# A change to a kernel

A Trainium2 kernel in Tile. Each change is traced through the code before it is run; then its result is given, and at the end why.

## The inputs

From the reference program:

~~~python
D_MODEL = 1024
BATCH = 1
SEQ = 2048
DEPTH = 1
DEC_BATCH = 1
DEC_SEQ = 64
PAST_LEN = 4096
CHUNK = 64
QBLK = 128
SB_HEADS = 8
SB_HEAD_DIM = 128
SB_WIDTH = SB_HEADS * SB_HEAD_DIM
POOL_WINDOWS = (2, 4, 8, 16)
POOL_GROUPS = len(POOL_WINDOWS)
POOL_WIDTH = D_MODEL
POOL_GROUP_DIM = POOL_WIDTH // POOL_GROUPS
POOL_BUF = max(POOL_WINDOWS) - 1
IN_COLS = 4 * SB_WIDTH + 2 * POOL_WIDTH + 2 * D_MODEL
EPS = 1e-6
kernel_name = "stickbreak_pool_gated_hybrid_step"
_drawn_inputs = setup_inputs
def setup_inputs(seed: int = 0) -> dict:
    key = jax.random.key(seed)
    ks = jax.random.split(key, 13)
    f = jnp.float32
    nrm = lambda k, s, sc: jax.random.normal(k, s, f) * sc
    return {
        "x_prompt": nrm(ks[0], (BATCH, SEQ, D_MODEL), 1.0),
        "x_sample": nrm(ks[1], (DEC_BATCH, DEC_SEQ, D_MODEL), 1.0),
        "cache_k": nrm(ks[2], (DEPTH, DEC_BATCH, PAST_LEN, SB_HEADS, SB_HEAD_DIM), 1.0),
        "cache_v": nrm(ks[3], (DEPTH, DEC_BATCH, PAST_LEN, SB_HEADS, SB_HEAD_DIM), 1.0),
        "state_pool": nrm(ks[4], (DEPTH, DEC_BATCH, POOL_BUF, POOL_WIDTH), 1.0),
        "norm_g": 1.0 + nrm(ks[5], (DEPTH, D_MODEL), 0.05),
        "w_in": nrm(ks[6], (DEPTH, D_MODEL, IN_COLS), D_MODEL ** -0.5),
        "w_pool": nrm(ks[7], (DEPTH, POOL_GROUPS, POOL_GROUP_DIM, POOL_GROUP_DIM), POOL_GROUP_DIM ** -0.5),
        "pool_scale": 1.0 + nrm(ks[8], (DEPTH, POOL_WIDTH), 0.1),
        "w_br_a": nrm(ks[9], (DEPTH, SB_WIDTH, D_MODEL), SB_WIDTH ** -0.5),
        "w_br_b": nrm(ks[10], (DEPTH, POOL_WIDTH, D_MODEL), POOL_WIDTH ** -0.5),
        "w_out": nrm(ks[11], (DEPTH, D_MODEL, D_MODEL), D_MODEL ** -0.5),
        "final_g": 1.0 + nrm(ks[12], (D_MODEL,), 0.05),
    }
def setup_inputs(seed=0):
    import zlib
    import numpy as np
    out = dict(_drawn_inputs(seed))
    spreads = {}
    factors = {'cache_k': 5.235}
    for name, (base, spread) in spreads.items():
        noise = np.random.default_rng([zlib.crc32(name.encode()), seed]).standard_normal(out[name].shape)
        drawn = base * np.exp(spread * noise) if base else spread * noise
        out[name] = __import__('jax').numpy.asarray(drawn.astype(out[name].dtype))
    for name, factor in factors.items():
        out[name] = (out[name] * factor).astype(out[name].dtype)
    return out
~~~

## The kernel

This version passes the check below. Parts that the changes do not touch are left out, as marked.

~~~python
from contextlib import ExitStack
import concourse.bass as bass
import concourse.tile as tile
from concourse import bass_utils, mybir
from concourse.masks import make_identity
from concourse._compat import with_exitstack
F32 = mybir.dt.float32
F32R = mybir.dt.float32r
AF = mybir.ActivationFunctionType
ALU = mybir.AluOpType
PSUM = bass.MemoryType.PSUM
DRAM = bass.MemoryType.DRAM
P = 128
D = 1024
# ... lines 15 to 17 left out
SEQ = 2048
DEC = 64
PAST = 4096
RA = SEQ // 2 + DEC
RB = SEQ // 2
R = SEQ + DEC
WINDOWS = (2, 4, 8, 16)
BUF = 15
EPS = 1e-6
# ... lines 27 to 33 left out
NR = 352
WFORMS = ("b11", "b21", "t2", "t1", "t3", "b22", "t4")
# ... lines 36 to 42 left out
):
    nc = tc.nc
    xp, xs = x_prompt[0], x_sample[0]
    yp, ys = y_prompt[0], y_sample[0]
# ... lines 47 to 50 left out
    dram = ctx.enter_context(tc.tile_pool(name="dram", bufs=1, space=DRAM))
# ... lines 52 to 56 left out
    m_d = dram.tile([D, R], F32, name="m_d")
    tw_d = dram.tile([3, 4, D // 2, D // 2], F32, name="tw_d")
# ... lines 59 to 63 left out
    def split(hi, lo, src, eng=None):
        if eng == "v":
            nc.vector.tensor_copy(hi, src)
        else:
            nc.scalar.copy(hi, src)
        (nc.gpsimd if eng == "g" else nc.vector).tensor_tensor(lo, src, hi.bitcast(F32), op=ALU.subtract)
    def rsqrt_of_mean(out, ss, tmp):
        v = tmp[0]
        nc.vector.tensor_scalar(v, ss, 1.0 / D, EPS, op0=ALU.mult, op1=ALU.add)
        nc.scalar.activation(tmp[1], v, AF.Sqrt)
        nc.vector.reciprocal(out, tmp[1])
        nc.vector.tensor_tensor(tmp[1], out, out, op=ALU.mult)
        nc.vector.tensor_tensor(tmp[1], tmp[1], v, op=ALU.mult)
        nc.vector.tensor_scalar(tmp[1], tmp[1], -0.5, 1.5, op0=ALU.mult, op1=ALU.add)
        nc.vector.tensor_tensor(out, out, tmp[1], op=ALU.mult)
# ... lines 79 to 84 left out
    waiting = []
    def mm_ns(n):
        return max(107.0, n * 0.4167)
    def defer(delay, fn):
        waiting.append((clock[0] + delay, fn))
# ... lines 90 to 116 left out
    with ExitStack() as front:
        pool = front.enter_context(tc.tile_pool(name="front", bufs=1, side="left"))
        psum = front.enter_context(tc.tile_pool(name="fpsum", bufs=2, space=PSUM))
        sidex = ExitStack()
        side = sidex.enter_context(tc.tile_pool(name="side", bufs=1, side="right"))
        attx = ExitStack()
        attp = attx.enter_context(tc.tile_pool(name="attp", bufs=1, side="right"))
# ... lines 124 to 139 left out
        def square_sum(c, b, m, xt):
            jk = attp.tile([P, 528], F32, name="jk", tag="be", bufs=8)
            acc = pool.tile([P, 1], F32, name="acc", tag="acc", bufs=4)
            nc.scalar.activation(jk[0:m, 0:512], xt[0:m, 0:512], AF.Square,
                                 accum_out=ss[0:m, c:c + 1] if b == 0 else acc[0:m])
# ... lines 145 to 148 left out
        def load_x(half, i, b, t):
            src, m = row_tile(half, i)
            nc.sync.dma_start(t[0:m, 0:512], src[:, b * 512:(b + 1) * 512])
            return m
        def norm_gain():
            g = []
            for b in range(2):
                g.append(attp.tile([P, 528], F32, name="g_bc", tag="be", bufs=8))
# ... lines 157 to 177 left out
        def prepare_x0(i0, i1):
            for i in range(i0, i1):
                m = DEC if i == 8 else P
                if 4 <= i < 8:
                    both = attp.tile([P, 2, 512], F32, name="xt2", tag="v", bufs=4)
                for b in range(2):
                    if i < 4:
                        xt = attp.tile([P, 512], F32, name="xt", tag=("khi", "klo")[b], bufs=4)
                    elif i < 8:
                        xt = both[:, b]
                    else:
                        xt = stage("xt")
# ... lines 190 to 202 left out
        def stats1():
            for i in range(8):
                for b in range(2):
                    xt = stage("xs")
# ... lines 207 to 210 left out
        def build_h1(i0, i1):
            gain = norm_gain()
            for i in range(i0, i1):
                for b in range(2):
                    xt = attp.tile([P, 528], F32, name="xb", tag="be", bufs=8)
# ... lines 216 to 218 left out
        def load_w(src, kts, width, eng=None):
# ... lines 220 to 223 left out
            for k in range(0, kts, step):
                raw = pool.tile([P, step, width], F32, name="raw", tag="raw", bufs=3)
# ... lines 226 to 228 left out
        def proj(groups, slabs, eng=None):
            ws = [load_w(win[:, col:col + P], KT, P, eng) for col, _ in slabs]
            for g, (c0, n) in enumerate(groups):
                for (whi, wlo), (_, evac) in zip(ws, slabs):
                    ps = psum.tile([P, 512], F32, name="pj")
# ... lines 234 to 258 left out
        def pool_group(half, gi):
            w = WINDOWS[gi]
            groups = groups_of(half)
            parts, gates = {}, {}
            wraw = pool.tile([P, 2, 256], F32, name="wraw", tag="raw", bufs=3)
# ... lines 264 to 267 left out
            def pooled(hi, lo, t0, n, ext, start):
                cur, width = ext, 1
                while width < w:
                    nxt = side.tile([P, 528], F32, name=f"s{2 * width}")
# ... lines 272 to 284 left out
            def evac_u(s):
                c = gi * 2 + s
                def evac(g, c0, n, ps):
# ... lines 288 to 291 left out
                    last = g == len(groups) - 1
# ... lines 293 to 309 left out
                    if s == 1:
                        for t in range(2):
                            row, r0 = (gi * 2 + t) * P, half * RA + c0
                            gates[t, g] = attp.tile([P, 528], F32, name="gbl", tag="be", bufs=8)
# ... lines 314 to 389 left out
        def head_proj(half, hd, fine=False):
# ... lines 391 to 446 left out
            def evac_g(g, c0, n, ps):
# ... lines 448 to 454 left out
                nc.vector.tensor_tensor(t, ps[:, 0:npr], t, op=ALU.mult)
                if npr < n:
                    t = side.tile([P, P], F32, name="gsm", tag="sgs", bufs=2)
                    nc.scalar.activation(t[:, 0:DEC], ps[:, npr:n], AF.Sigmoid)
                    nc.vector.tensor_tensor(t[:, 0:DEC], ps[:, npr:n], t[:, 0:DEC], op=ALU.mult)
                    nc.sync.dma_start(sg_d[hd], t[:, 0:DEC])
            if fine:
                yield from proj(FINE_B if half else FINE_A, [(OFF_K + col, evac_k), (OFF_V + col, evac_v)], "g")
            else:
                yield from proj(groups, [(OFF_K + col, evac_k)])
                yield from proj(groups, [(OFF_V + col, evac_v)])
            yield from proj(groups, [(OFF_Q + col, evac_q)])
            yield from proj(groups, [(OFF_GA + col, evac_g)])
            heads[half, hd] = out
        def strictly_causal(t, fill):
            nc.gpsimd.affine_select(out=t, in_=t, compare_op=ALU.is_gt, fill=fill, base=0,
                                    pattern=[[-1, P]], channel_multiplier=1)
        def weights_of_block(z, off, carry, diag=False, be=None):
            if be is None:
                be = attp.tile([P, 528], F32, name="be", tag="be", bufs=8)
# ... lines 475 to 477 left out
            if carry is None:
# ... lines 479 to 485 left out
            nc.vector.tensor_tensor_scan(rev, rev, rev, 1.0, op0=ALU.mult, op1=ALU.bypass)
            nxt = attp.tile([P, 1], F32, name="carry", tag="carry", bufs=10)
            nc.gpsimd.tensor_copy(nxt, om[:, off:off + 1])
            nc.vector.tensor_tensor(be[:, off:512], be[:, off:512], om[:, off + 1:513], op=ALU.mult)
            return be, nxt
# ... lines 491 to 493 left out
        class Stream:
            def __init__(self, half):
# ... lines 496 to 501 left out
                self.split = {}
# ... lines 503 to 506 left out
            def scores(self, n):
# ... lines 508 to 510 left out
                for cc in range(2 * self.half - 1, -1, -1):
                    if cc in out["k"]:
                        continue
                    for kind, chunk in (("k", kchunk), ("v", vchunk)):
                        raw = attp.tile([P, 512], F32, name=f"{kind}back", tag=f"{kind}raw", bufs=2)
                        nc.sync.dma_start(raw, kvd[kind, hd, cc])
                        out[kind][cc] = chunk()
                        split(*out[kind][cc], raw, "g")
# ... lines 519 to 523 left out
                qs = slice(i * P, (i + 1) * P)
# ... lines 525 to 530 left out
            def transposes(self, n):
# ... lines 532 to 537 left out
                ahi, alo = self.split[n] = split_weights()
                s = slice(i0 * P, 512)
                split(ahi[:, s], alo[:, s], tr[:, s])
                return 109.0 * (4 - i0)
            def products(self, n):
                hd, qb, c, j = self.units[n]
                vhi, vlo = heads[self.half, hd]["v"][c]
                ahi, alo = self.split.pop(n)
                first, last = c == qb and j == 0, c == 0 and j == 3
                if first:
                    self.acc = psum.tile([P, 512], F32, name="att")
                s = slice(j * P if c == qb else 0, 512)
                js = slice(j * P, (j + 1) * P)
                nc.tensor.matmul(self.acc[:, s], vhi[:, js], ahi[:, s], start=first, stop=False)
                nc.tensor.matmul(self.acc[:, s], vlo[:, js], ahi[:, s], start=False, stop=False)
                nc.tensor.matmul(self.acc[:, s], vhi[:, js], alo[:, s], start=False, stop=last)
                if last:
                    o = outgoing("ao")
                    nc.scalar.copy(o, self.acc)
                    nc.gpsimd.tensor_tensor(o, o, heads[self.half, hd]["g"][qb][:, 0:512], op=ALU.mult)
                    r0 = self.half * RA + (qb - 2 * self.half) * 512
                    nc.sync.dma_start(aT_d[hd * P:(hd + 1) * P, r0:r0 + 512], o)
                return 3 * mm_ns(512 - s.start)
            def steps(self, hd):
                end = len(self.units)
                while self.n < end + 5 and (hd is None or (self.n < end and self.units[self.n][0] == hd)):
                    n = self.n
                    self.n += 1
                    if n < end:
                        yield self.scores(n)
                    if 0 <= n - 4 < end:
                        yield self.transposes(n - 4)
                    if 0 <= n - 5 < end:
                        yield self.products(n - 5)
        def sample_stream():
# ... lines 573 to 576 left out
            def keys(n):
                hp, c = units[n]
                hs = slice(2 * hp, 2 * hp + 2)
                ks = [kchunk(), kchunk()]
                if c == NEW:
# ... lines 582 to 588 left out
                    q2 = [attp.tile([P, 2, P], F32R, name=nm, bufs=1) for nm in ("q2", "q2h")]
                    nc.gpsimd.memset(q2[1].bitcast(F32), 0.0)
                    for hh in range(2):
                        cs = slice(hh * DEC, (hh + 1) * DEC)
                        cl = slice(P - DEC - hh * DEC, P - hh * DEC)
                        split(q2[0][:, hh, cs], q2[0][:, hh, cl], t[:, 0, hh, :], "v")
                        nc.vector.tensor_copy(q2[1][:, hh, cs], t[:, 0, hh, :])
                        split(ks[hh][0][:, 0:DEC], ks[hh][1][:, 0:DEC], t[:, 1, hh, :], "v")
                    qs[hp] = q2
                    st[n] = ks
                    yield 1.0
                    return
                raws = []
                for e in range(2):
                    raw = attp.tile([P, 2, 2 * P], F32, name="kraw", bufs=2)
                    r0 = c * 512 + e * 256
                    nc.sync.dma_start(raw, ck[r0:r0 + 256, hs, :].rearrange("(j p) h d -> p j (h d)", p=P))
                    raws.append(raw)
                for hh in range(2):
# ... lines 608 to 611 left out
                    split(ks[hh][0], ks[hh][1], tr)
                    yield 436.0
                st[n] = ks
            def scores(n):
                hp, c = units[n]
                hs = slice(2 * hp, 2 * hp + 2)
# ... lines 618 to 622 left out
                be = attp.tile([P, 528], F32, name="be", tag="be", bufs=8)
                for hh in range(2):
# ... lines 625 to 630 left out
                    own = slice(hh * DEC, (hh + 1) * DEC)
                    nc.scalar.copy(be[own, off:512], z[P - DEC - hh * DEC:P - hh * DEC, off:512])
                    nc.vector.tensor_tensor(be[own, off:512], z[own, off:512], be[own, off:512], op=ALU.add)
                be, carry[0] = weights_of_block(be, off, None if new else carry[0], be=be)
                vs = []
                for e in range(1 if new else 2):
                    raw = attp.tile([P, 2, 2 * P], F32, name="vraw", bufs=2)
                    v = attp.tile([P, 2, 2, 2, P], F32R, name="v2", tag="v", bufs=4)
                    rv = raw.rearrange("p j (h d) -> p j h d", h=2)
                    if new:
                        for hh in range(2):
                            nc.sync.dma_start(raw[0:DEC, 0, hh * P:(hh + 1) * P], sv_d[2 * hp + hh])
                        split(v[0:DEC, 0, :, 0, :], v[0:DEC, 0, :, 1, :], rv[0:DEC, 0])
                    else:
                        r0 = c * 512 + e * 256
                        nc.sync.dma_start(raw, cv[r0:r0 + 256, hs, :].rearrange("(j p) h d -> p j (h d)", p=P))
                        split(v[:, :, :, 0, :], v[:, :, :, 1, :], rv)
                    vs.append(v)
                st[n] = (be, off, vs)
                return 4 * mm_ns(m) + (107 if new else 0)
            def transposes(n):
# ... lines 652 to 659 left out
                split(a[0:m, 0:nt, :, 0, :], a[0:m, 0:nt, :, 1, :],
# ... lines 661 to 663 left out
            def products(n):
                hp, c = units[n]
                a, vs, m, nt = st.pop(n)
                if c == NEW:
                    accs[0] = psum.tile([P, 512], F32, name="att")
                acc = accs[0]
                for j in range(nt):
                    for hh in range(2):
                        nc.tensor.matmul(acc[:, hh * 256:(hh + 1) * 256],
# ... lines 673 to 675 left out
                if c == 0:
                    parts = []
                    for hh in range(2):
                        o = side.tile([P, P], F32, name="as", tag="sgs", bufs=2)
                        nc.scalar.copy(o, acc[:, hh * 256:hh * 256 + P])
                        nc.vector.tensor_tensor(o, acc[:, hh * 256 + P:(hh + 1) * 256], o, op=ALU.add)
                        parts.append(o)
                    def done():
# ... lines 684 to 687 left out
                        nc.vector.tensor_tensor(o2[:, 0:P], tr[:, 0:P], gs[hp].rearrange("p h q -> p (h q)"),
                                                op=ALU.mult)
                        for hh in range(2):
                            k = 2 * hp + hh
                            nc.sync.dma_start(aT_d[k * P:(k + 1) * P, 1024:RA], o2[:, hh * DEC:(hh + 1) * DEC])
                        return 109.0
                    defer(3000, done)
                return nt * 2 * mm_ns(256)
            end = len(units)
            for n in range(-1, end + 2):
                if n + 1 < end:
                    yield from keys(n + 1)
                if 0 <= n < end:
                    yield scores(n)
                if 0 <= n - 1 < end:
                    yield transposes(n - 1)
                if 0 <= n - 2 < end:
                    yield products(n - 2)
        SAMPLE_NS = 32 * 3070.0 + 4 * 1500.0
        def heads_phase(half, first):
            att = Stream(half)
            pns = 4 * slab_ns(half)
            run((first, pns))
# ... lines 711 to 714 left out
                    load_state()
            settle(True)
            return chain(att.steps(H - 1), att.steps(None)), att.head_ns(H - 1) + 6000.0
        fine_ns = 2 * 24 * mm_ns(256)
        first = head_proj(0, 0, True)
        prepare_x0(0, 2)
        run((build_h0(0, 2), 1.0))
        run((take(first, 1.0), 1.0))
        for i0, i1 in ((2, 4), (4, 6), (6, 9)):
            prepare_x0(i0, i1)
        for i0, i1 in ((2, 4), (4, 6), (6, 9)):
            run((take(first, fine_ns - 1000), fine_ns), (build_h0(i0, i1), 4 * 436.0))
        constants()
        tail_att, tail_ns = heads_phase(0, first)
        pns = slab_ns(0)
        run((tail_att, tail_ns), (chain(*[proj(GROUPS_A, [branch_gate(0, c)]) for c in range(2)]), 2 * pns))
        rest = []
        for g in range(4):
            rest += [proj(GROUPS_A, [branch_gate(0, c)]) for c in (2 * g, 2 * g + 1) if c > 1]
            rest.append(proj(GROUPS_A, [merge_gate(0, 3 * g)]))
            rest.append(pool_group(0, g))
            rest += [proj(GROUPS_A, [merge_gate(0, 3 * g + i)]) for i in (1, 2)]
        rest += [proj(GROUPS_A, [merge_gate(0, c)]) for c in range(12, 2 * KT - 2)]
        run((sample_stream(), SAMPLE_NS), (chain(*rest), 28.0 * pns))
        fin = proj(GROUPS_A, [merge_gate(0, c) for c in (2 * KT - 2, 2 * KT - 1)])
        run((take(fin, 48 * mm_ns(512) - 1), 1.0))
        run((fin, 2 * 24 * (mm_ns(256) + mm_ns(320))), (build_h1(0, 4), 8 * 436.0))
        settle(True)
        first = head_proj(1, 0, True)
        run((take(first, 2 * fine_ns - 1), 2 * fine_ns), (build_h1(4, 8), 8 * 436.0))
        tail_att, tail_ns = heads_phase(1, first)
        pns = slab_ns(1)
        run((tail_att, tail_ns), (chain(*[proj(GROUPS_B, [branch_gate(1, c)]) for c in range(4)]), 4 * pns))
        rest = []
        for g in range(4):
            rest += [proj(GROUPS_B, [branch_gate(1, c)]) for c in (2 * g, 2 * g + 1) if c > 3]
            rest.append(pool_group(1, g))
        rest.append(proj(GROUPS_B, [merge_gate(1, 0)]))
        run((chain(*rest), 1.0))
        settle(True)
        attx.close()
        sidex.close()
        wright = ctx.enter_context(tc.tile_pool(name="wright", bufs=1, side="right"))
        rform = ctx.enter_context(tc.tile_pool(name="rform", bufs=1, side="right"))
        wpool = {nm: wright for nm in WFORMS[:4]}
# ... lines 760 to 776 stand in the diff
            else:
                r, c = (int(x) - 1 for x in nm[1:])
                src = weights[i][r * 512:(r + 1) * 512, c * 512:(c + 1) * 512]
            raw = wright.tile([P, 2, 512], F32, name="wraw", bufs=2)
            nc.sync.dma_start(raw, src[k * P:(k + 2) * P].rearrange("(k p) c -> p k c", p=P))
            def halves():
                if k == 0:
                    wf[i, nm] = [wpool[nm].tile([P, 4, 512], F32R, name=f"{nm}{part}") for part in ("hi", "lo")]
                hi, lo = wf[i, nm]
                split(hi[:, k:k + 2], lo[:, k:k + 2], raw)
            return halves
        def forms(i, nms):
            todo = [(nm, k) for nm in nms for k in (0, 2)]
            ahead = [form_half(i, *h) for h in todo[:2]]
            yield 1.0
            for n in range(len(todo)):
                ahead.pop(0)()
                if n + 2 < len(todo):
                    ahead.append(form_half(i, *todo[n + 2]))
                yield 1.0
        def row_form():
            return [rform.tile([P, 4, NR], F32R, name=nm, bufs=2) for nm in ("rhi", "rlo")]
# ... lines 799 to 805 stand in the diff
                for k in (0, 2):
                    raw = wright.tile([P, 2, 512], F32, name="wraw", bufs=2)
                    src = aT_d[p * 512 + k * P:p * 512 + (k + 2) * P, 0:NR].rearrange("(k p) r -> p k r", p=P)
# ... lines 809 to 817 stand in the diff
    def product(ps, stat, mov, first, cols, rows):
        for k in range(4):
            nc.tensor.matmul(ps, stat[0][:, k, cols], mov[0][:, k, rows], start=first and k == 0, stop=False,
                             skip_group_check=True)
            nc.tensor.matmul(ps, stat[0][:, k, cols], mov[1][:, k, rows], start=False, stop=False,
                             skip_group_check=True)
            nc.tensor.matmul(ps, stat[1][:, k, cols], mov[0][:, k, rows], start=False, stop=k == 3,
                             skip_group_check=True)
    E = mybir.EngineType
    bpsum = ctx.enter_context(tc.tile_pool(name="bpsum", bufs=2, space=PSUM))
    ahead = {}
    def kept(ps, name):
        t = kept_tile(name)
        if len(ps.shape) == 2:
            t = t.rearrange("p a b -> p (a b)")[0:ps.shape[0], 0:ps.shape[1]]
        nc.scalar.copy(t, ps)
        return t
    pairs = [(half * RA + i * P, half * 1024 + i * P) for half in range(2) for i in range(0, 8, 2)]
    merged, of, s34 = {}, {}, {}
    def fetch(n):
        r0 = pairs[n][0]
        merged[n] = [pool.tile([P, 4, 256], F32, name=nm) for nm in ("mt", "mb")]
        for h in range(2):
            nc.sync.dma_start(merged[n][h], m_d[h * 512:(h + 1) * 512, r0:r0 + 256].rearrange("(k p) r -> p k r", p=P))
    def residual(src, m):
        xt = pool.tile([P, D], F32, name="xo", bufs=4)
        nc.sync.dma_start(xt[0:m], src)
        return xt
    def residuals(n):
        r = pairs[n][1]
        return [residual(xp[r + i * P:r + (i + 1) * P], P) for i in range(2)]
    def blocks(n):
        top, bot = merged[n]
        return top[:, :, 0:P], bot[:, :, 0:P], top[:, :, P:], bot[:, :, P:]
    def group(n, names, srcs):
        hi, lo = (t.rearrange("p a b -> p (a b)")[:, 0:len(names) * 512].rearrange("p (j k c) -> p j k c", k=4, c=P)
                  for t in row_form())
        for j, (nm, src) in enumerate(zip(names, srcs)):
            split(hi[:, j], lo[:, j], src)
            of[n, nm] = (hi[:, j], lo[:, j])
    def out_a(n):
        r11, r12, r21, r22 = blocks(n)
        group(n, ("a11", "a12"), (r11, r12))
    def sum_tile(name):
        t = gates.tile([P, 2, NR], F32, name=name, tag="mp", bufs=3)
        return t.rearrange("p a b -> p (a b)")[:, 0:512].rearrange("p (k c) -> p k c", k=4)
    def out_b(n):
        r11, r12, r21, r22 = blocks(n)
        s1, s2 = sum_tile("s1"), sum_tile("s2")
        s34[n] = [kept_tile(nm).rearrange("p a b -> p (a b)")[:, 0:512].rearrange("p (k c) -> p k c", k=4)
                  for nm in ("s3", "s4")]
        nc.vector.tensor_tensor(s1, r21, r22, op=ALU.add)
        nc.vector.tensor_tensor(s2, s1, r11, op=ALU.subtract)
        group(n, ("s2", "s1"), (s2, s1))
        nc.vector.tensor_tensor(s34[n][0], r11, r21, op=ALU.subtract)
        nc.vector.tensor_tensor(s34[n][1], r12, s2, op=ALU.subtract)
    def out_c(n):
        group(n, ("s3", "s4"), s34.pop(n))
    def out_d(n):
        t = wright.tile([P, 2, 512], F32R, name="a22", tag="wraw", bufs=2)
        of[n, "a22"] = [t[:, j].rearrange("p (k c) -> p k c", k=4) for j in range(2)]
        split(*of[n, "a22"], blocks(n)[3])
    with tc.manual_schedule(engines={E.PE, E.DVE, E.Activation, E.SP}):
        gates = ctx.enter_context(tc.tile_pool(name="gates", bufs=1, side="left"))
        rowx = ExitStack()
        rowp = rowx.enter_context(tc.tile_pool(name="rowp", bufs=1, side="left"))
        order = [(i, t, p) for i in range(2) for t in range(3) for p in range(7)]
        leave = [(i, t, a, 4 * b + 2 * cc) for i in range(2) for t in range(3)
                 for a, b in ((0, 0), (1, 1), (0, 1), (1, 0)) for cc in range(2)]
        raws, sgs_, mps, x1, x2, x5, xs_, ys_ = {}, {}, {}, {}, {}, {}, {}, {}
        def load_rows(s, nm):
            i, t, _ = order[s]
            src = (aT_d, bT_d)[i]
            a, b = int(nm[1]) - 1, int(nm[2]) - 1
            raws[nm] = rowp.tile([P, 4, NR], F32, name=nm)
            r0 = (2 * t + a) * NR
            nc.sync.dma_start(raws[nm], src[b * 512:(b + 1) * 512, r0:r0 + NR].rearrange("(k p) r -> p k r", p=P))
        def sum3():
            raws["s3"] = rowp.tile([P, 4, NR], F32, name="s3")
            nc.vector.tensor_tensor(raws["s3"], raws["r11"], raws["r21"], op=ALU.subtract)
        def sum12():
            nc.vector.tensor_tensor(raws["r21"], raws["r21"], raws["r22"], op=ALU.add)
            nc.vector.tensor_tensor(raws["r11"], raws["r21"], raws["r11"], op=ALU.subtract)
        def sum4():
            nc.vector.tensor_tensor(raws["r12"], raws["r12"], raws["r11"], op=ALU.subtract)
        def make(s):
            if s < len(order):
                rf[s] = row_form()
                split(rf[s][0], rf[s][1], raws[("r11", "r12", "r11", "r21", "s3", "r12", "r22")[order[s][2]]])
            elif s == len(order):
                out_a(0)
            else:
                out_b(0)
        def where(n):
            i, t, a, c = leave[n]
            return i, c, slice((2 * t + a) * NR, (2 * t + a + 1) * NR)
        def load_gate(n):
            if n < len(leave):
                i, c, rs = where(n)
                sgs_[n] = gates.tile([P, 2, NR], F32, name="sg", bufs=5)
                r0 = i * D + c * P
                nc.sync.dma_start(sgs_[n], sm_d[r0:r0 + 2 * P, rs].rearrange("(j p) r -> p j r", p=P))
        def load_other(n):
            if n < len(leave) and leave[n][0]:
                i, c, rs = where(n)
                mps[n] = gates.tile([P, 2, NR], F32, name="mp", bufs=3)
                nc.sync.dma_start(mps[n], mp_d[c * P:(c + 2) * P, rs].rearrange("(j p) r -> p j r", p=P))
        count = [0]
        def emit(src, other):
            n = count[0]
            count[0] += 1
            i, c, rs = where(n)
            sg = sgs_.pop(n)
            if other is not None:
                nc.vector.tensor_tensor(other, src, other, op=ALU.add)
                src = other
            nc.vector.tensor_tensor(sg, src, sg, op=ALU.mult)
            if i:
                nc.vector.tensor_tensor(sg, sg, mps.pop(n), op=ALU.add)
            nc.gpsimd.dma_start((mp_d, m_d)[i][c * P:(c + 2) * P, rs].rearrange("(j p) r -> p j r", p=P), sg)
# ... lines 938 to 954 stand in the diff
        for n in range(3):
            load_gate(n)
        load_rows(0, "r12")
        sum3()
        sum12()
        for s, (i, t, p) in enumerate(order):
            r = rf.pop(s)
            more = s - p + 7 < len(order)
            for cc in range(2):
                if p == 0:
                    xs_[cc] = bpsum.tile([P, 2, 512], F32, name="x")
                elif p in (1, 3):
                    ys_[cc] = bpsum.tile([P, 2, 512], F32, name="y")
                acc = (xs_ if p in (0, 2, 4, 6) else ys_)[cc]
                for j in range(2):
                    c = 2 * cc + j
                    product(acc[:, j, 0:NR], wf[i, WFORMS[p]], r, p in (0, 1, 3),
                            slice(c * P, (c + 1) * P), slice(0, NR))
                out = acc[:, :, 0:NR]
                if p == 0:
                    x1[cc] = kept(out, "x1")
                elif p == 1:
                    emit(out, x1[cc])
                elif p == 2:
                    x2[cc] = kept(out, "x2")
                elif p == 3:
                    x5[cc] = kept(out, "x5")
                elif p == 4:
                    emit(out, x5[cc])
                elif p == 5:
                    emit(out, x2[cc])
                else:
                    emit(out, None)
                if cc == 1:
                    make(s + 2)
                    if p == 0:
                        sum4()
                    if more and p == 5:
# ... lines 993 to 1092 stand in the diff
         ((1, 1, SEQ, H, DH), 'float32'), ((1, 1, SEQ, H, DH), 'float32'), ((1, 1, BUF, D), 'float32'),
         ((1, 1, DEC, H, DH), 'float32'), ((1, 1, DEC, H, DH), 'float32'), ((1, 1, BUF, D), 'float32')]
def kernel(**inputs):
    import numpy as _np
    import concourse.bacc as _bacc
    import concourse.tile as _tile
    from concourse import mybir as _mybir
    from concourse.bass_utils import run_bass_kernel_spmd as _run
    nc = _bacc.Bacc("TRN2", target_bir_lowering=False, num_devices=1)
    arrays, args = {}, []
    for name in _INS:
        a = _np.ascontiguousarray(inputs[name])
        arrays[f"in_{name}_dram"] = a
        args.append(nc.dram_tensor(f"in_{name}_dram", a.shape, _mybir.dt.from_np(a.dtype), kind="ExternalInput").ap())
    for i, (shape, dtype) in enumerate(_OUTS):
        dt = _mybir.dt.from_np(_np.dtype(dtype))
        args.append(nc.dram_tensor(f"out_{i}_dram", shape, dt, kind="ExternalOutput").ap())
    with _tile.TileContext(nc) as tc:
        with tc.manual_schedule(engines={_mybir.EngineType.PE}):
            kernel_body(tc, *args)
    r = _run(nc, [arrays], core_ids=[0])
    return tuple(r.results[0][f"out_{i}_dram"] for i in range(len(_OUTS)))
~~~

## The check

Each version is built for the chip and then run in the instruction-level simulator with its race detector on. The run must end, and the outputs must be finite and agree with the reference within bounds. A version can fail by a data race, a semaphore race, a deadlock, NaN or inf, wrong values, a read of memory that it has not written, or a refusal by the build. The simulator fills memory that was never written with NaN and refuses most reads of bytes that still belong to an earlier tile. Tile gives a tile its slot at its first write; tiles of one tag take their slots in the order in which the code first writes them, while other ready work may be reordered; a deadlock over slots is found when the kernel is built. The race detector takes semaphore waits and drains, with what follows from them, as order. Queue order serves between TensorE's matmuls and transposes, except in the row-tile case below; on another engine it does not order a compute instruction's write after an earlier compute instruction's read, whatever the distance. It also counts as data races, when nothing orders them, two engines on one PSUM bank and 32-partition quadrant, reads included; two matmuls from different row tiles of one tiling mode into one bank and quadrant; and two Pool instructions in which different Q7 cores both read or both write the same 16 partitions, the cores being counted from each operand's start partition. A wait on an engine's compute instruction covers its earlier compute instructions. Most reads of SBUF or PSUM bytes last written under another tensor's name are refused, padding included.

## Change 1, to the kernel above

~~~diff
--- before.py
+++ after.py
@@ -760,17 +760,32 @@
         weights = (w_br_a[0], w_br_b[0], w_out[0])
         def kept_tile(name):
             return rform.tile([P, 2, NR], F32, name=name, tag="kept", bufs=4)
+        def differences(t):
+            return ((0, t["b11"], t["b12"], t["b11"]), (2, t["b12"], t["b22"], t["b12"]),
+                    (1, t["b22"], t["b22"], t["b11"]), (3, t["b21"], t["b21"], t["b22"]))
         def weight_sums(i):
             for k in range(4):
                 t = {}
                 for nm, r, c in (("b11", 0, 0), ("b12", 0, 1), ("b22", 1, 1), ("b21", 1, 0)):
                     t[nm] = kept_tile("ws").rearrange("p a b -> p (a b)")[:, 0:512]
                     nc.gpsimd.dma_start(t[nm], weights[i][r * 512 + k * P:r * 512 + (k + 1) * P, c * 512:(c + 1) * 512])
-                for j, out, x, y in ((0, "b11", "b12", "b11"), (2, "b12", "b22", "b12"),
-                                     (1, "b22", "b22", "b11"), (3, "b21", "b21", "b22")):
-                    nc.vector.tensor_tensor(t[out], t[x], t[y], op=ALU.subtract)
-                    nc.gpsimd.dma_start(tw_d[i, j, k * P:(k + 1) * P, :], t[out])
+                for j, out, x, y in differences(t):
+                    nc.gpsimd.tensor_tensor(out, x, y, op=ALU.subtract)
+                    nc.gpsimd.dma_start(tw_d[i, j, k * P:(k + 1) * P, :], out)
                 yield 1.0
+        def sums_step(i, k):
+            t = {}
+            for h in range(2):
+                r = h * 512 + k * P
+                raw = wright.tile([P, 2, 512], F32, name="wraw", bufs=2)
+                nc.sync.dma_start(raw, weights[i][r:r + P, :].rearrange("p (j c) -> p j c", j=2))
+                for j in range(2):
+                    t[f"b{h + 1}{j + 1}"] = raw[:, j]
+            def compute():
+                for j, out, x, y in differences(t):
+                    nc.vector.tensor_tensor(out, x, y, op=ALU.subtract)
+                    nc.gpsimd.dma_start(tw_d[i, j, k * P:(k + 1) * P, :], out)
+            return compute
         def form_half(i, nm, k):
             if nm[0] == "t":
                 src = tw_d[i, int(nm[1]) - 1]
@@ -799,7 +814,6 @@
         wf, rf = {}, {}
         def before_closing():
             yield from weight_sums(0)
-            yield from forms(0, WFORMS[:4])
             yield from weight_sums(1)
             for p in range(2):
                 hi, lo = rf[p] = row_form()
@@ -809,9 +823,9 @@
                     nc.sync.dma_start(raw[:, :, 0:NR], src)
                     split(hi[:, k:k + 2], lo[:, k:k + 2], raw[:, :, 0:NR])
                     yield 1.0
-            yield from weight_sums(2)
+            yield from forms(0, ("b11", "b21", "t1", "t2"))
         run((chain(*[proj(GROUPS_B, [merge_gate(1, c)]) for c in range(1, 2 * KT)]), 15 * slab_ns(1)),
-            (before_closing(), 25.0))
+            (before_closing(), 21.0))
         settle(True)
     wleft = ctx.enter_context(tc.tile_pool(name="wleft", bufs=1, side="left"))
     wpool.update((nm, wleft) for nm in WFORMS[4:])
@@ -938,17 +952,23 @@
             load_other(n + 2)
             load_gate(n + 3)
         when = {}
-        for base, nms, at in ((2, WFORMS[4:], [5, 6, 7, 8, 9, 10]),
-                              (28, WFORMS, [30 + (8 * h) // 5 for h in range(14)]),
-                              (70, WFORMS, list(range(71, 85)))):
-            when.setdefault(base, []).append((base // 28, nms))
+        for i, base, nms, at in ((0, 2, WFORMS[4:], [5, 6, 7, 8, 9, 10]),
+                                 (1, 28, WFORMS, [30 + (8 * h) // 5 for h in range(14)]),
+                                 (2, 70, WFORMS, [71 + h for h in range(10)] + [83, 84, 85, 87])):
+            when.setdefault(base, []).append((i, nms))
             for h in at:
                 when.setdefault(h, []).append(None)
+        sums_at = {11 + 4 * k: k for k in range(4)}
         def weights_at(h):
+            if h - 2 in sums_at:
+                pending.pop()()
             for w in when.get(h, ()):
                 if w is not None:
                     wnext[0] = forms(*w)
                 next(wnext[0])
+            if h in sums_at:
+                pending.append(sums_step(2, sums_at[h]))
+        pending = []
         wnext = [None]
         for nm in ("r21", "r11", "r22"):
             load_rows(0, nm)
@@ -993,100 +1013,134 @@
                         sum3()
                     if more and p == 6:
                         sum12()
-                weights_at(2 * s + cc)
-                if more and (p, cc) in ((2, 0), (3, 0), (5, 0), (5, 1)):
-                    load_rows(s + 7 - p, {2: "r11", 3: "r21", 5: ("r12", "r22")[cc]}[p])
                 if not more and (p, cc) == (4, 1):
                     rowx.close()
                     pool = ctx.enter_context(tc.tile_pool(name="back", bufs=1, side="left"))
                     fetch(0)
+                weights_at(2 * s + cc)
+                if more and (p, cc) in ((2, 0), (3, 0), (5, 0), (5, 1)):
+                    load_rows(s + 7 - p, {2: "r11", 3: "r21", 5: ("r12", "r22")[cc]}[p])
+                if not more and (p, cc) == (6, 0):
                     xts = residuals(0)
+        left, right, whole, cols = slice(0, 512), slice(512, 1024), slice(0, 512), slice(0, P)
+        g_bc = []
+        done = []
+        def norm_sums(i):
+            xt, m, _ = done[i]
+            for b in range(2):
+                jk = pool.tile([P, 512], F32, name="bjk")
+                nc.scalar.activation(jk[0:m], xt[0:m, b * 512:(b + 1) * 512], AF.Square,
+                                     accum_out=acc[b][0:m, i:i + 1])
+        def norm_root(n=2, m=P):
+            nc.vector.tensor_tensor(acc[0][0:m, 0:n], acc[0][0:m, 0:n], acc[1][0:m, 0:n], op=ALU.add)
+            nc.vector.tensor_scalar(acc[2][0:m, 0:n], acc[0][0:m, 0:n], 1.0 / D, EPS, op0=ALU.mult, op1=ALU.add)
+            nc.scalar.activation(acc[3][0:m, 0:n], acc[2][0:m, 0:n], AF.Sqrt)
+        def norm_scale(n=2, m=P):
+            v, tmp, out = (acc[j][0:m, 0:n] for j in (2, 3, 4))
+            nc.vector.reciprocal(out, tmp)
+            nc.vector.tensor_tensor(tmp, out, out, op=ALU.mult)
+            nc.vector.tensor_tensor(tmp, tmp, v, op=ALU.mult)
+            nc.vector.tensor_scalar(tmp, tmp, -0.5, 1.5, op0=ALU.mult, op1=ALU.add)
+            nc.vector.tensor_tensor(out, out, tmp, op=ALU.mult)
+            for i in range(n):
+                xt, m, dst = done[i]
+                for b in range(2):
+                    bs = slice(b * 512, (b + 1) * 512)
+                    nc.vector.scalar_tensor_tensor(xt[0:m, bs], xt[0:m, bs], acc[4][0:m, i:i + 1], g_bc[b][0:m],
+                                                   op0=ALU.mult, op1=ALU.mult)
+                    nc.gpsimd.dma_start(dst[:, bs], xt[0:m, bs])
+        def join(xt, bs, ps, other):
+            if other is not None:
+                nc.vector.tensor_tensor(xt[:, bs], xt[:, bs], other, op=ALU.add)
+            nc.vector.tensor_tensor(xt[:, bs], ps, xt[:, bs], op=ALU.add)
+        def accumulator(nm):
+            return bpsum.tile([P, 2, 512], F32, name=nm)[:, 0]
         weights_at(84)
-        out_d(0)
-    wo = {nm: wf[2, nm] for nm in WFORMS}
-    left, right, whole, cols = slice(0, 512), slice(512, 1024), slice(0, 512), slice(0, P)
-    g_bc = []
-    for b in range(2):
-        g_bc.append(gates.tile([P, 2, NR], F32, name="fg_bc", tag="sg", bufs=5).rearrange("p a b -> p (a b)")[:, 0:512])
-        nc.sync.dma_start(g_bc[b], final_g.rearrange("(a d) -> a d", a=1)[:, b * 512:(b + 1) * 512].broadcast_to([P, 512]))
-    def finish(xt, m, dst):
-        acc = [pool.tile([P, 1], F32, name=f"acc{i}", bufs=2) for i in range(4)]
-        for b in range(2):
-            jk = pool.tile([P, 512], F32, name="bjk")
-            nc.scalar.activation(jk[0:m], xt[0:m, b * 512:(b + 1) * 512], AF.Square, accum_out=acc[b][0:m])
-        nc.vector.tensor_tensor(acc[0][0:m], acc[0][0:m], acc[1][0:m], op=ALU.add)
-        rs = pool.tile([P, 1], F32, name="rs", bufs=2)
-        rsqrt_of_mean(rs[0:m], acc[0][0:m], [acc[2][0:m], acc[3][0:m]])
-        for b in range(2):
+        for n, (_, r) in enumerate(pairs):
+            wo = {nm: wf.get((2, nm)) for nm in WFORMS}
+            f = {nm: of.pop((n, nm)) for nm in ("a11", "a12", "s2", "s1")}
+            last = n + 1 == len(pairs)
+            x = accumulator("x")
+            product(x, f["a11"], wo["b11"], True, cols, whole)
+            x1 = kept(x, "x1")
+            if n:
+                norm_sums(1)
+            else:
+                weights_at(85)
+            z = accumulator("y")
+            product(z, f["a12"], wo["b21"], True, cols, whole)
+            join(xts[0], left, z, x1)
+            if n:
+                norm_root()
+            out_c(n)
+            f.update((nm, of.pop((n, nm))) for nm in ("s3", "s4"))
+            if not last:
+                fetch(n + 1)
+            else:
+                tail = [pool.tile([P, 4, 256], F32, name=nm) for nm in ("mt", "mb")]
+                for h in range(2):
+                    src = m_d[h * 512:(h + 1) * 512, 1024:RA].rearrange("(k p) r -> p k r", p=P)
+                    nc.sync.dma_start(tail[h][:, :, 0:DEC], src)
+            product(x, f["s2"], wo["t2"], False, cols, whole)
+            x2 = kept(x, "x2")
+            if n:
+                norm_scale()
+            y = accumulator("y")
+            product(y, f["s1"], wo["t1"], True, cols, whole)
+            x5 = kept(y, "x5")
+            if n == 0:
+                weights_at(87)
+                out_d(0)
+                wo["t4"] = wf[2, "t4"]
+                acc = [pool.tile([P, 2], F32, name=f"acc{i}") for i in range(5)]
+                for b in range(2):
+                    t = gates.tile([P, 2, NR], F32, name="fg_bc", tag="sg", bufs=5)
+                    g_bc.append(t.rearrange("p a b -> p (a b)")[:, 0:512])
+                    nc.sync.dma_start(g_bc[b], final_g.rearrange("(a d) -> a d", a=1)[:, b * 512:(b + 1) * 512].broadcast_to([P, 512]))
+            if not last:
+                out_a(n + 1)
+            else:
+                both = row_form()
+                for h in range(2):
+                    both[h] = both[h].rearrange("p a b -> p (a b)")[:, 0:512].rearrange("p (k c) -> p k c", k=4)
+                    split(both[h][:, :, 0:DEC], both[h][:, :, DEC:P], tail[h][:, :, 0:DEC])
+            product(x, f["s3"], wo["t3"], False, cols, whole)
+            join(xts[1], right, x, x5)
+            nxt = residuals(n + 1) if not last else [residual(xs, DEC)]
+            product(y, f["s4"], wo["b22"], False, cols, whole)
+            join(xts[0], right, y, x2)
+            done = [(xts[i], P, yp[r + i * P:r + (i + 1) * P]) for i in range(2)]
+            if not last:
+                out_b(n + 1)
+            product(x, of.pop((n, "a22")), wo["t4"], False, cols, whole)
+            norm_sums(0)
+            join(xts[1], left, x, None)
+            if not last:
+                out_d(n + 1)
+            xts = nxt
+        xt = xts[0]
+        norm_sums(1)
+        norm_root()
+        for b, terms in enumerate((((0, "b11"), (1, "b21")), ((0, "b11"), (0, "t1"), (1, "b22")))):
+            ps = accumulator("x")
+            left_to_do = 4 * len(terms)
+            for h, nm in terms:
+                for k in range(4):
+                    first = left_to_do == 4 * len(terms)
+                    left_to_do -= 1
+                    nc.tensor.matmul(ps, both[h][:, k], wo[nm][0][:, k], start=first, stop=False, skip_group_check=True)
+                    nc.tensor.matmul(ps[0:DEC], both[h][:, k, 0:DEC], wo[nm][1][:, k], start=False,
+                                     stop=left_to_do == 0, skip_group_check=True)
             bs = slice(b * 512, (b + 1) * 512)
-            nc.vector.scalar_tensor_tensor(xt[0:m, bs], xt[0:m, bs], rs[0:m], g_bc[b][0:m],
-                                           op0=ALU.mult, op1=ALU.mult)
-            nc.sync.dma_start(dst[:, bs], xt[0:m, bs])
-    def join(xt, bs, ps, other):
-        if other is not None:
-            nc.vector.tensor_tensor(xt[:, bs], xt[:, bs], other, op=ALU.add)
-        nc.vector.tensor_tensor(xt[:, bs], ps, xt[:, bs], op=ALU.add)
-    def accumulator(nm):
-        return bpsum.tile([P, 2, 512], F32, name=nm)[:, 0]
-    for n, (_, r) in enumerate(pairs):
-        f = {nm: of.pop((n, nm)) for nm in ("a11", "a12", "s2", "s1", "a22")}
-        last = n + 1 == len(pairs)
-        x = accumulator("x")
-        product(x, f["a11"], wo["b11"], True, cols, whole)
-        x1 = kept(x, "x1")
-        z = accumulator("y")
-        product(z, f["a12"], wo["b21"], True, cols, whole)
-        out_c(n)
-        f.update((nm, of.pop((n, nm))) for nm in ("s3", "s4"))
-        join(xts[0], left, z, x1)
-        if not last:
-            fetch(n + 1)
-        product(x, f["s2"], wo["t2"], False, cols, whole)
-        x2 = kept(x, "x2")
-        y = accumulator("y")
-        product(y, f["s1"], wo["t1"], True, cols, whole)
-        x5 = kept(y, "x5")
-        if not last:
-            out_a(n + 1)
-            nxt = residuals(n + 1)
-        else:
-            both = row_form()
-            tail = [pool.tile([P, 4, 256], F32, name=nm) for nm in ("mt", "mb")]
-            for h in range(2):
-                src = m_d[h * 512:(h + 1) * 512, 1024:RA].rearrange("(k p) r -> p k r", p=P)
-                nc.sync.dma_start(tail[h][:, :, 0:DEC], src)
-                both[h] = both[h].rearrange("p a b -> p (a b)")[:, 0:512].rearrange("p (k c) -> p k c", k=4)
-                split(both[h][:, :, 0:DEC], both[h][:, :, DEC:P], tail[h][:, :, 0:DEC])
-            xt = residual(xs, DEC)
-        product(x, f["s3"], wo["t3"], False, cols, whole)
-        join(xts[1], right, x, x5)
-        product(y, f["s4"], wo["b22"], False, cols, whole)
-        join(xts[0], right, y, x2)
-        if not last:
-            out_b(n + 1)
-        product(x, f["a22"], wo["t4"], False, cols, whole)
-        join(xts[1], left, x, None)
-        if not last:
-            out_d(n + 1)
-        for i in range(2):
-            finish(xts[i], P, yp[r + i * P:r + (i + 1) * P])
-        if not last:
-            xts = nxt
-    for b, terms in enumerate((((0, "b11"), (1, "b21")), ((0, "b11"), (0, "t1"), (1, "b22")))):
-        ps = accumulator("x")
-        left_to_do = 4 * len(terms)
-        for h, nm in terms:
-            for k in range(4):
-                first = left_to_do == 4 * len(terms)
-                left_to_do -= 1
-                nc.tensor.matmul(ps, both[h][:, k], wo[nm][0][:, k], start=first, stop=False, skip_group_check=True)
-                nc.tensor.matmul(ps[0:DEC], both[h][:, k, 0:DEC], wo[nm][1][:, k], start=False,
-                                 stop=left_to_do == 0, skip_group_check=True)
-        bs = slice(b * 512, (b + 1) * 512)
-        t = kept(ps[DEC:P], "low")
-        nc.vector.tensor_tensor(xt[0:DEC, bs], t, xt[0:DEC, bs], op=ALU.add)
-        nc.vector.tensor_tensor(xt[0:DEC, bs], ps[0:DEC], xt[0:DEC, bs], op=ALU.add)
-    finish(xt, DEC, ys)
+            if b == 0:
+                norm_scale()
+                done = [(xt, DEC, ys)]
+            t = kept(ps[DEC:P], "low")
+            nc.vector.tensor_tensor(xt[0:DEC, bs], t, xt[0:DEC, bs], op=ALU.add)
+            nc.vector.tensor_tensor(xt[0:DEC, bs], ps[0:DEC], xt[0:DEC, bs], op=ALU.add)
+        norm_sums(0)
+        norm_root(1, DEC)
+        norm_scale(1, DEC)
 _INS = ['x_prompt', 'x_sample', 'cache_k', 'cache_v', 'state_pool', 'norm_g', 'w_in', 'w_pool',
         'pool_scale', 'w_br_a', 'w_br_b', 'w_out', 'final_g']
 _OUTS = [((1, SEQ, D), 'float32'), ((1, DEC, D), 'float32'),
~~~

### Trace

1. The diff, hunk by hunk.
 - `differences(t)` yields tile slices; `weight_sums` subtracts on `nc.gpsimd` (tag "kept", 4 slots).
 - `sums_step(2, k)`: two "wraw" tiles (2 slots) by SP, DVE subtraction in place, Pool DMA to `tw_d[2]`.
 - `before_closing`: sums 0, sums 1, rows, then `forms(0, b11 b21 t1 t2)`; weight 25 becomes 21.
 - `when`, `sums_at`, `pending`: new times, last weight halves at 83, 84, 85, 87.
 - `fetch(0)` precedes `weights_at`; `residuals(0)` goes to (6, 0).
 - The final loop enters the manual schedule; norm is split into `norm_sums`, `norm_root`, `norm_scale` over five `acc` [P,2] tiles; outputs leave by Pool DMA; `out_d(0)` and `g_bc` move inside trip 0.

2. `differences`: does in-place updating keep the values? The tuple holds slices and each loop trip runs before the next. b11 = b12-b11; b12 = b22-b12; b22 = b22-(new b11); b21 = b21-(new b22). The removed loop had the same order and indices (0, 2, 1, 3). The Pool operands are F32 SBUF starting at partition 0, so each core keeps its own 16 partitions. Pool has no PSUM operand here. Values are unchanged.

3. `sums_step`: `t[f"b{h + 1}{j + 1}"] = raw[:, j]`, with rows `h*512+k*P` and column half j, gives b12 = row half 0, column half 1, matching the old `(r, c)`. Loads fall at h = 11, 15, 19, 23 and `pending.pop()()` at 13, 17, 21, 25, so one entry is pending at a time. `pending = []` is bound before any call.

4. Could "wraw" starve? `forms(0, WFORMS[4:])` has 6 halves: first `next` at 2, halves at 5..10, so both slots are free after 10. Loads at 15 wait for the Pool DMAs issued for 13, which wait for DVE at 13, which waits for SP at 11. All lie earlier. Forms for i=1 start at 28, after 25. `tw_d[2]` is complete in program order at 25 and first read by t2's loads after 70. No cycle.

5. Forms for i=2: 14 halves plus a starting `next` need 15 calls: 70, 71..80, 83, 84, 85, 87. That is 1+10+4 = 15. Half 0 runs at 71, half 9 at 80, b22 at 83 and 84, t4 at 85 and 87. Does a new form overwrite one still needed? Phase i=1 last uses p at s = 35+p, h = 70+2p and 71+2p. b11 is rewritten at 71 after product (35, cc 1); b21 at 73; t2 at 75; t1 at 77; t3 at 79; b22 at 83 (last read 81); t4 at 85 (last read 83). Each rewrite follows its product.

6. `wo` at n=0: `wf.get((2, nm))` runs after `weights_at(84)`, so b22 holds the new list, while t4 is None. `wo["t4"] = wf[2, "t4"]` follows `weights_at(87)` and precedes `product(x, of.pop((n, "a22")), wo["t4"], ...)`. Loads: half 12 at 83, half 13 at 84, each after the split that frees its slot. `out_d(0)` takes "wraw" after 87. Complete.

7. `before_closing` yields 4+4+4+9 = 21, matching the new weight. `forms(0, ...)` reads `tw_d[0]` slots t1 and t2, written by `weight_sums(0)` earlier; the t3 and t4 forms are made later. Consistent.

8. Slots of mt/mb, one each. In trip 0, `fetch(1)` is written before `out_d(0)`, and `out_d(0)` reads `merged[0]` through `blocks(0)[3]`, the bottom tile. Is the data lost, or does the build lock? `merged[0]` is still in the dict, and a slot comes at first write, so fetch(1)'s mb DMA must wait on SP until `out_d(0)`'s ACT copy and DVE subtraction finish. Between the two stand ACT x2, x5 and the half-13 split, DVE's part of that split, and PE products s2/t2 and s1/t1. Half 13's raw was loaded at 84, before fetch(1) on SP; a22's slot follows half 12. `g_bc` and `residuals(1)` queue on SP behind, and nothing before `out_d(0)` reads them. So the wait is met with each engine in its own order. For n≥1, `out_d(n)` ended the previous trip.

9. "rhi"/"rlo", 2 slots: a11/a12, s2/s1, then `out_c` reuses a11/a12's after both products; `out_a(n+1)` follows `y` with s1; `out_b(n+1)` follows product s4. On the last trip `both` takes `out_a`'s place and lives to the end. "kept", 4 slots: s3, s4, x1, then x2, x5 after `out_c`; x1 is read by the first join, x5 and x2 before `out_b(n+1)`. "xo", 4 slots: `residuals(n+1)` follows `norm_scale` of trip n-1, so its two older tiles can leave.

10. Norm state. n=0 ends with `norm_sums(0)`, after both joins of `xts[0]`. n=1 starts with `norm_sums(1)` on the same `done`, whose `xts[1]` was joined right and left. `norm_root()` then reads columns 0:2, both written; `norm_scale()` uses acc[2..4] before `done` is replaced. After n=7 the same is done, then `done = [(xt, DEC, ys)]`, `norm_root(1, DEC)`. The generator over `acc[j][0:m, 0:n]` is unpacked before the loop rebinds `m`. `g_bc` is loaded in trip 0 and first read in trip 1. Every read has a writer.

11. Same-engine write after read on `acc`: `reciprocal` into acc[4] follows older DVE reads of acc[4]. It waits for ACT's Sqrt, which waits for DVE's acc[2] write, which comes after those reads; a wait covers earlier instructions. tmp is rewritten after `reciprocal` read it, but that write also reads `out`, so it waits for `reciprocal`. Ordered.

12. PSUM: x and y tags, two 2-bank slots each, fill 8 banks as before. x is read by ACT or DVE between products; Tile serializes two engines on one bank. Accumulation starts with `first` True only for each tile's first product, one group per bank. Closed.

13. Weighing. No fault survived. The riskiest access is fetch(1)'s mb DMA ahead of `out_d(0)`, closed by `out_d(0)` needing only loads issued by `weights_at(84)`; how the builder orders listed engines against each other is the remaining doubt. The forecast is a pass, with a slot deadlock as the alternative.

Verdict before the run: it passes the check (chance of passing: 77 in 100).

### Result

The version passed the check. It also gave the right result on a Trainium2 chip.

## Why change 1 passed

A near version deadlocked:

~~~text
DeadlockException: Deadlock detected!
Tile a22_27213 (needed by I-27214, InstTensorCopy from kernel.py::68) is waiting for a slot of tag 'wraw' of pool 'wright' (bufs=2); all of that tag's slots are held by wraw_27207, wraw_27211.
Tile mb_27257 (needed by I-27259, InstDMACopy from kernel.py::855) is waiting for a slot of tag 'mb' (without tag= or offset=, a tile's tag is its name) of pool 'back' (bufs=1); all of that tag's slots are held by mb_27050.
If the tiles on a line above must be live at the same time, raise bufs= for their tag or give some of them another tag.
  line 1164, in kernel: with _tile.TileContext(nc) as tc:
~~~

From that version to this one:

~~~diff
--- before.py
+++ after.py
@@ -1057,8 +1057,7 @@
             return bpsum.tile([P, 2, 512], F32, name=nm)[:, 0]
         weights_at(84)
-        out_d(0)
         for n, (_, r) in enumerate(pairs):
             wo = {nm: wf.get((2, nm)) for nm in WFORMS}
-            f = {nm: of.pop((n, nm)) for nm in ("a11", "a12", "s2", "s1", "a22")}
+            f = {nm: of.pop((n, nm)) for nm in ("a11", "a12", "s2", "s1")}
             last = n + 1 == len(pairs)
             x = accumulator("x")
@@ -1092,4 +1091,5 @@
             if n == 0:
                 weights_at(87)
+                out_d(0)
                 wo["t4"] = wf[2, "t4"]
                 acc = [pool.tile([P, 2], F32, name=f"acc{i}") for i in range(5)]
@@ -1113,5 +1113,5 @@
             if not last:
                 out_b(n + 1)
-            product(x, f["a22"], wo["t4"], False, cols, whole)
+            product(x, of.pop((n, "a22")), wo["t4"], False, cols, whole)
             norm_sums(0)
             join(xts[1], left, x, None)
~~~

The fragile place is `out_d(0)`. Its "a22" tile uses tag "wraw" (`bufs=2`), which it shares with the raw loads of the t4 form.

At 83 half 10 is split and half 12 loaded. At 84 half 11 is split and half 13 loaded. After `weights_at(84)` both slots therefore hold t4 raws, and only the splits at 85 and 87 release them. Here `out_d(0)` stands after `weights_at(87)`, so both releases are written before it.

The near version called `out_d(0)` straight after `weights_at(84)`. The message shows a22_27213 waiting while wraw_27207 and wraw_27211 hold both slots; these are likely halves 12 and 13. The half-12 split that would free one is written later, in `weights_at(85)`, on the same ACT queue behind the blocked copy. `manual_schedule` lists ACT, so that order stands.

The mb line follows: `fetch(1)` needs the slot of mb_27050, which `out_d(0)` still has to read. This version also writes `fetch(1)` ahead of `out_d(0)`, but nothing `out_d(0)` needs is queued behind that DMA.

The deciding rule, from the message and the code: a tile needing a slot must not precede, on an in-order engine, the reads that free it.

The trace in hindsight. The forecast was right. Steps 6 and 8 decided it: step 6 put half 12's load at 83, half 13's at 84 and `out_d(0)` after 87, and step 8 traced the mb wait back to `out_d(0)`. Recounting the calls (15), the yields (21) and the banks (8) agrees with the code. 

Step 13 named the mb DMA as riskiest; the near run shows the "wraw" slots at the head of the cycle, which step 6 had closed. Step 13's doubt about how the builder orders the listed engines is settled for this build: no cycle was found, and the chip run gave the right result. No step rested on left-out lines.

To carry over. When a prefetching generator's calls are spread out and another tile borrows its tag, count which slots hold loaded but unread tiles at the borrower's place, and check that the reads freeing one are written before it on the in-order engines.
